# A change to a kernel

A Trainium2 kernel in raw Bass. Each change is traced through the code before it is run; then its result is given, and at the end why.

## The inputs

From the reference program:

~~~python
D_MODEL = 1024
BATCH = 1
SEQ = 256
DEPTH = 1
D_MIX = D_MODEL
HEAD_DIM = 64
MLSTM_HEADS = (D_MIX // 2) // HEAD_DIM
MOBA_HEADS = (D_MIX // 2) // HEAD_DIM
MLSTM_WIDTH = MLSTM_HEADS * HEAD_DIM
MOBA_WIDTH = MOBA_HEADS * HEAD_DIM
MLSTM_CHUNK = 128
CONV_WIDTH = 4
MOBA_BLOCK = 256
MOBA_TOPK = 3
MOBA_Q_CHUNK = 64
N_EXPERTS = 32
TOP_K = 4
D_FF = D_MODEL
SWIGLU_LIMIT = 7.0
SWIGLU_ALPHA = 1.702
PLE_DIM = 256
RMS_EPS = 1e-6
PROJ_COLS = 4 * MLSTM_WIDTH + 2 * MLSTM_HEADS + 3 * MOBA_WIDTH
kernel_name = "hymba_mlstm_moba_moe_block"
_drawn_inputs = setup_inputs
def setup_inputs(seed: int = 0) -> dict:
    key = jax.random.key(seed)
    ks = jax.random.split(key, 24)
    L = DEPTH
    def nrm(k, shape, scale):
        return jax.random.normal(k, shape, jnp.float32) * scale
    return {
        "x": nrm(ks[0], (BATCH, SEQ, D_MODEL), 1.0),
        "p": nrm(ks[1], (DEPTH, BATCH, SEQ, PLE_DIM), 1.0),
        "mix_norm_g": 1.0 + nrm(ks[2], (L, D_MODEL), 0.02),
        "w_in": nrm(ks[3], (L, D_MODEL, PROJ_COLS), D_MODEL ** -0.5),
        "conv_w": nrm(ks[4], (L, CONV_WIDTH, 2 * MLSTM_WIDTH), CONV_WIDTH ** -0.5),
        "conv_b": nrm(ks[5], (L, 2 * MLSTM_WIDTH), 0.02),
        "igate_b": nrm(ks[6], (L, MLSTM_HEADS), 0.1),
        "fgate_b": jnp.linspace(3.0, 6.0, MLSTM_HEADS, dtype=jnp.float32) + nrm(ks[7], (L, MLSTM_HEADS), 0.1),
        "mlstm_head_g": 1.0 + nrm(ks[8], (L, MLSTM_HEADS, HEAD_DIM), 0.02),
        "q_norm_g": 1.0 + nrm(ks[9], (L, HEAD_DIM), 0.02),
        "k_norm_g": 1.0 + nrm(ks[10], (L, HEAD_DIM), 0.02),
        "w_out": nrm(ks[11], (L, D_MIX, D_MODEL), D_MIX ** -0.5),
        "ffn_norm_g": 1.0 + nrm(ks[12], (L, D_MODEL), 0.02),
        "w_router": nrm(ks[13], (L, D_MODEL, N_EXPERTS), D_MODEL ** -0.5),
        "b_router": nrm(ks[14], (L, N_EXPERTS), 0.01),
        "w_gate_up": nrm(ks[15], (L, N_EXPERTS, D_MODEL, 2 * D_FF), D_MODEL ** -0.5),
        "b_gate_up": nrm(ks[16], (L, N_EXPERTS, 2 * D_FF), 0.02),
        "w_down": nrm(ks[17], (L, N_EXPERTS, D_FF, D_MODEL), D_FF ** -0.5),
        "b_down": nrm(ks[18], (L, N_EXPERTS, D_MODEL), 0.02),
        "ple_norm_g": 1.0 + nrm(ks[19], (L, D_MODEL), 0.02),
        "w_ple_gate": nrm(ks[20], (L, D_MODEL, D_MODEL), D_MODEL ** -0.5),
        "w_ple_proj": nrm(ks[21], (L, PLE_DIM, D_MODEL), PLE_DIM ** -0.5),
    }
def setup_inputs(seed=0):
    import zlib
    import numpy as np
    out = dict(_drawn_inputs(seed))
    spreads = {}
    factors = {'igate_b': 64.0,
     'q_norm_g': 4.822,
     'b_gate_up': 5.928,
     'b_down': 6.833,
     'ple_norm_g': 46.166}
    for name, (base, spread) in spreads.items():
        noise = np.random.default_rng([zlib.crc32(name.encode()), seed]).standard_normal(out[name].shape)
        drawn = base * np.exp(spread * noise) if base else spread * noise
        out[name] = __import__('jax').numpy.asarray(drawn.astype(out[name].dtype))
    for name, factor in factors.items():
        out[name] = (out[name] * factor).astype(out[name].dtype)
    return out
~~~

## The kernel

This version passes the check below. Parts that the changes do not touch are left out, as marked.

~~~python
from contextlib import ExitStack
import concourse.bass as bass
from concourse import mybir
F32 = mybir.dt.float32
I32 = mybir.dt.int32
U32 = mybir.dt.uint32
ALU = mybir.AluOpType
ACT = mybir.ActivationFunctionType
AX = mybir.AxisListType
P = 128
EPS = 1e-6
LIMIT = 7.0
# ... lines 13 to 18 left out
def hybrid_layer(nc, x, p, mix_norm_g, w_in, conv_w, conv_b, igate_b, fgate_b, mlstm_head_g, q_norm_g,
                 k_norm_g, w_out, ffn_norm_g, w_router, b_router, w_gate_up, b_gate_up, w_down, b_down,
                 ple_norm_g, w_ple_gate, w_ple_proj, out):
    S, D = x.shape[1:]
# ... lines 23 to 25 left out
    K = D // P
    TT = S // P
# ... lines 28 to 79 left out
    with ctx:
        def sb(name, shape, dt=F32):
            return ctx.enter_context(nc.sbuf_tensor(name, shape, dt))
        def sem(name):
            return ctx.enter_context(nc.semaphore(name))
        hu = ctx.enter_context(nc.psum_tensor("hu", [P, 4, NB], F32))
# ... lines 86 to 88 left out
        ident = sb("ident", [P, P])
# ... lines 90 to 105 left out
        early = arena[:, TT * D:]
        stat = sb("stat", [P, 64])
        keep = stat[:, 40:41]
# ... lines 109 to 140 left out
        gpart = num_xg[:, 0:S]
# ... lines 142 to 152 left out
        expo, dmat, smat = (early[:, i * 2 * TRI:(i + 1) * 2 * TRI].rearrange("p (a b) -> p a b", a=2) for i in range(3))
        decays = early[:, 0:2 * 2 * TRI].rearrange("p (a b) -> p a b", a=4)
        w_r = early[:, 6 * TRI + S:6 * TRI + 2 * S].rearrange("p (k e) -> p k e", k=K)
        before, ones = (early[:, 6 * TRI + 4 * S + i * P:6 * TRI + 4 * S + (i + 1) * P] for i in range(2))
        arow, mrow, negm, negmt, zrow = (early[0:H, 6 * TRI + i * S:6 * TRI + (i + 1) * S] for i in range(5))
        xg = num_xg[:, VX:VX + K * P].rearrange("p (k s) -> p k s", k=K)
        onehot = num_xg[:, NB:NB + S].rearrange("p (t e s) -> p t e s", t=TT, e=2)
        gatesT = num_xg[64:64 + E, NB + S:NB + 2 * S]
        ghot = early[:, 0:2 * S].rearrange("p (t e r s) -> p t e r s", t=TT, e=2, r=2)
        ghotT = early[:, 2 * S:4 * S].rearrange("p (e t) -> p e t", e=2)
        junk = early[:, 2816:2816 + NB]
        x2T = num_xg[:, 0:K * S].rearrange("p (t k s) -> p t k s", t=TT, k=K)
        lpart = early[:, 2048:2048 + S]
        eq = early[:, 2304:2304 + S].rearrange("p (t e k) -> p t e k", t=TT, e=E)
        xg0 = early[:, 2048:2048 + K * P].rearrange("p (k s) -> p k s", k=K)
        out_s = [num_xg[:, 0:NB], early[:, 4 * S:4 * S + NB]]
        pT = ple_s[:, TT - 1, D - NB:D].rearrange("p (k s) -> p k s", s=S)
        lin2 = ring[:, X3_SLOT, 0:TT * D].rearrange("p (t d) -> p t d", t=TT)
        y_junk = early[:, 2560:2560 + NB]
# ... lines 172 to 177 stand in the diff
        count_consts = sem("count_consts")
        x_loaded = [sem(f"x_loaded{t}") for t in range(TT)]
        wr_loaded = sem("wr_loaded")
        rows_loaded = sem("rows_loaded")
        mix_loaded = sem("mix_loaded")
# ... lines 183 to 189 stand in the diff
        wo_half = sem("wo_half")
        half_added = sem("half_added")
        total_ps = sem("total_ps")
        ring_full = [sem(f"ring_full{i}") for i in range(RING)]
        chunk_done = sem("chunk_done")
        job_ps = sem("job_ps")
        gpart_ps = sem("gpart_ps")
        gpart_ready = sem("gpart_ready")
        ss_ready = sem("ss_ready")
        sum_ready = sem("sum_ready")
        part_summed = sem("part_summed")
        root_warm = sem("root_warm")
        root_ready = sem("root_ready")
        rstd_ready = sem("rstd_ready")
        post_act = sem("post_act")
# ... lines 205 to 344 left out
        def done_job(j, ins):
            ins.then_inc(chunk_done if last_of_chunk(j) else job_ps, 1)
# ... lines 347 to 351 left out
        def selections(pair):
            return pair + 1 + (pair >= NEXT_PAIR)
        def gathers(pair):
            return 2 + 2 * selections(pair - 1) if pair else 2
        QUAD_BANKS = [hu[:, 2, :], hu[:, 3, :], po[:, 0, :], po[:, 1, :]]
        def moe_slot(m):
            return arena[:, 0:4096] if SLOT_OF[m] == X_SLOT else ring[:, SLOT_OF[m], :]
        def gated(expert):
            return num_xg[:, VX:VX + NB] if expert == E - 1 else early[:, 3072:3072 + NB]
        X3_BANKS = [po[:, 1, :], hu[:, 0, :], hu[:, 2, :], hu[:, 3, :]]
        LAST_BANKS = [aux[:, 0, :], aux[:, 1, :], hu[:, 1, :], po[:, 0, :]]
        FIN = [(0, 0, NB), (1, 0, NB), (2, 0, NB), (3, 0, NB // 2), (3, NB // 2, NB)]
        def fin_bank(q, lo, hi):
            return (po[:, 1, :] if lo else LAST_BANKS[q])[:, lo:hi]
        def out_bank(q, lo):
            return po[:, 0, :] if lo else hu[:, q, :]
# ... lines 368 to 373 stand in the diff
        def _(sp):
            sp.dma_start(xt[:, 0, :], x_src[:, 0, :]).then_inc(x_loaded[0], 16)
            def load(n, dst, src):
                if n >= 6:
                    sp.wait_ge(chunk_done, n - 6 + 1)
                sp.dma_start(dst, src).then_inc(ring_full[PRE_SLOT[n]], 16)
            for k, loaded in ((0, first_loaded), (2, second_loaded), (4, third_loaded)):
                sp.dma_start(slot(0, NB, K)[:, k:k + 2, :], w_in_k[:, k:k + 2, SECTIONS[0]:SECTIONS[0] + NB]).then_inc(loaded, 16)
            sp.dma_start(xt[:, 1, :], x_src[:, 1, :]).then_inc(x_loaded[1], 16)
            load(0, slot(0, NB, K)[:, 6:K, :], w_in_k[:, 6:K, SECTIONS[0]:SECTIONS[0] + NB])
            sp.wait_ge(zero_ready, 2)
            sp.dma_start(w_if[:, :, 0:2 * H], w_in_k[:, :, IG:IG + 2 * H]).then_inc(small_loaded, 16)
            for n in range(1, len(SECTIONS)):
                load(n, slot(n, NB, K), w_in_k[:, :, SECTIONS[n]:SECTIONS[n] + NB])
                if n == 5:
                    sp.dma_start(pt_in[:], p_src).then_inc(late_loaded, 16)
                    sp.dma_start(g_head[:], mlstm_head_g[0].rearrange("h d -> (h d)")
                                 .rearrange("(o n) -> o n", o=1).to_broadcast([P, W])).then_inc(late_loaded, 16)
                    sp.dma_start(g_perm[:], ffn_norm_g[0].rearrange("(q k) -> q k", k=K)).then_inc(late_loaded, 16)
                    sp.dma_start(brb[:], b_router.to_broadcast([P, E])).then_inc(late_loaded, 16)
# ... lines 394 to 400 left out
            sp.dma_start(negbc.rearrange("p h s -> p (h s)"), negm_d.rearrange("h s -> (h s)").rearrange("(o n) -> o n", o=1)
                         .to_broadcast([P, H * S])).then_inc(negbc_loaded, 16)
# ... lines 403 to 504 left out
        def _(pool):
# ... lines 506 to 509 left out
            g.memset(ident[:], 0.0).then_inc(zero_ready, 1)
            g.memset(sel_part[:], 0.0).then_inc(zero_ready, 1)
            pool.wait_ge(zero_ready, 4)
            g.affine_select(out=ident[:], in_=ident[:], compare_op=ALU.not_equal, fill=1.0, base=0,
# ... lines 514 to 538 left out
            def mask_decay(h):
                pool.wait_ge(dmat_ready, h + 1)
                d = decays[:, h % 4, :].rearrange("p (b s) -> p b s", b=3)[:, 0:3:2, :]
                g.tensor_tensor(d, d, tri[:].rearrange("p (o s) -> p o s", o=1).to_broadcast([P, 2, P]),
                                ALU.mult).then_inc(dmask_ready, 1)
            def head_squares(grp):
                pool.wait_ge(post_step, POST * grp + 4)
                c = grp * S
                g.tensor_tensor(hm[:, :, W + c:W + c + S], hm[:, :, c:c + S], hm[:, :, c:c + S], ALU.mult)\
                 .then_inc(post_sq, 1)
            def output_gain(tt):
                pool.wait_ge(og_ready, tt + 1)
                g.tensor_tensor(og[:, tt, :], og[:, tt, :], g_head[:], ALU.mult).then_inc(ogg_ready, 1)
# ... lines 552 to 568 left out
            g.tensor_tensor(w_r[:], w_r[:], cols[:, :, 9:10].to_broadcast([P, K, E]), ALU.mult).then_inc(wr_ready, 1)
        @block.tensor
        def _(pe):
            mm = nc.tensor.matmul
# ... lines 573 to 584 left out
            def job(j):
                n = JOB_CHUNK[j]
                bank = hu[:, j % 2, :]
                if j >= 2:
                    evacuated(j - 2)
                if JOB_CHUNK[j - 1] != n:
                    wait_chunk(pe, n)
                if j < J_QK or j >= J_V:
                    tt = j % 2
                    for k in range(K):
                        last = mm(bank, hT[:, k, tt * P:(tt + 1) * P], slot(n, NB, K)[:, k, :],
                                  start=(k == 0), stop=(k == K - 1))
                else:
                    ct = (j - J_QK) % 4
                    for k in range(K):
                        last = mm(bank[:, 0:S], slot(n, NB, K)[:, k, ct * P:(ct + 1) * P], hT[:, k, :],
                                  start=(k == 0), stop=(k == K - 1))
                done_job(j, last)
            def w_out_part(q, ks, lo=0, hi=NB):
                tt, b = divmod(q, HALVES)
                bank = out_bank(q, lo)
                for k in ks:
                    n = CHUNK_WO_B if k >= 4 else CHUNK_WO_A
                    last = mm(bank[:, lo:hi], mixT[:, k, tt * P:(tt + 1) * P],
                              slot(n, D, 4)[:, k % 4, b * NB + lo:b * NB + hi], start=(k == 4), stop=(k == 3))
                return last
            def keep_warm(bank, count):
                for j in range(count):
                    tr(bank[:, j % 4 * P:(j % 4 + 1) * P], ident[:], ident[:])
            pe.wait_ge(zeros_ready, 1)
            for j in range(7):
                mm(hu[:, 1, j % 4 * P:(j % 4 + 1) * P], zeros, zeros, start=True, stop=True)
            pe.wait_ge(const_ready, 2)
            def raw_transposes(tt):
                pe.wait_ge(x_loaded[tt], 16)
                for k in range(K):
                    last = tr(QUAD_BANKS[2 * tt + k // 4][:, (k % 4) * P:(k % 4 + 1) * P], xt[:, tt, k:D:K], ident[:])
                    if k % 4 == 3:
                        last.then_inc(xT_ps, 1)
            def raw_job(tt, ks):
                for k in ks:
                    last = mm(hu[:, tt, :], rawT[:, k, tt * P:(tt + 1) * P], slot(0, NB, K)[:, k, :], start=(k == 0),
                              stop=(k == K - 1), skip_group_check=True)
                return last
            raw_transposes(0)
            for k in range(4):
                pe.wait_ge(hT_act, k + 1)
                if k == 0:
                    pe.wait_ge(first_loaded, 16)
                elif k == 2:
                    pe.wait_ge(second_loaded, 16)
                raw_job(0, [k])
            pe.wait_ge(hT_dve, 1)
            pe.wait_ge(third_loaded, 16)
            raw_job(0, range(4, 6))
# ... lines 640 to 649 stand in the diff
            for k in range(K):
                c = 32 * (k % 4)
                last = mm(aux[c:c + 32, 1, 0:S], w_if[:, k, :], rawT[:, k, :], start=(k < 4), stop=(k >= 4),
                          skip_group_check=True)
            last.then_inc(gpart_ps, 1)
            pe.wait_ge(rows_loaded, 16 * 8)
# ... lines 656 to 668 stand in the diff
                    pe.wait_ge(bqT_ready, i - 1)
                elif i == 0:
                    pe.wait_ge(gate_step, GATE_STEPS)
                for j in range(4):
                    last = tr(aux[:, i % 2, j * P:(j + 1) * P], normed[:, i % 2, j * P:(j + 1) * P], ident[:])
                last.then_inc(normT_ps, 1)
# ... lines 675 to 687 stand in the diff
            job(5)
            def head_rows(h):
                return slice(DH * (h % 2), DH * (h % 2) + DH)
            def moba_scores(i):
                if i == 0:
                    pe.wait_ge(bqT_ready, 4)
                else:
                    pe.wait_ge(bias_ready, 2 * i)
                for tt, (lo, hi) in enumerate(((0, P), (P, TRI))):
                    for h in (2 * i, 2 * i + 1):
                        r = head_rows(h)
                        q, k = bqT[r, h // 2, :], bqT[r, 4 + h // 2, :]
                        last = mm(po[:, h % 2, lo:hi], q[:, tt * P:(tt + 1) * P], k[:, 0:hi - lo], start=True, stop=True)
                last.then_inc(bscore_ps, 1)
            def moba_transposes(h):
# ... lines 703 to 708 left out
                for b in range(3):
                    last = tr((aux[:, 0, :] if h % 2 else hu[:, 2, :])[:, b * P:(b + 1) * P],
                              smat[:, h % 2, b * P:(b + 1) * P], ident[:])
                last.then_inc(pnT_ps, 1)
            def moba_values(i):
# ... lines 714 to 719 left out
                for tt, (lo, hi) in enumerate(((0, S), (S, TRI))):
                    for h in (2 * i, 2 * i + 1):
                        last = mm(bank[head_rows(h), tt * P:S], vb[:, tt, h * DH:(h + 1) * DH], dmat[:, h % 2, lo:hi],
# ... lines 723 to 725 left out
            for i in range(H // 2):
                job(J_QK + 2 * i)
                if i:
                    moba_values(i - 1)
                job(J_QK + 2 * i + 1)
# ... lines 731 to 734 left out
            def mlstm_scores(i):
# ... lines 736 to 741 left out
                for lo in (0, P):
                    for h in (2 * i, 2 * i + 1):
                        r = head_rows(h)
                        q, k = qkT[r, h // 2, :], qkT[r, 4 + h // 2, :]
                        last = mm(po[:, h % 2, 2 * lo:2 * lo + S - lo], k[:, lo:lo + P], q[:, lo:S], start=True, stop=True)
                last.then_inc(mscore_ps, 1)
            def mlstm_num(h):
# ... lines 749 to 757 left out
                mm(bank[:, 0:n], s[:, 0:P], vx[:, 0, h, :], start=True, stop=True)
                mm(bank[:, n:2 * n], s[:, P:S], vx[:, 0, h, :], start=True, stop=False)
                mm(bank[:, n:2 * n], s[:, S:TRI], vx[:, 1, h, :], start=False, stop=True).then_inc(num_ps, 1)
            def output_transposes(grp, bank):
                pe.wait_ge(hm_ready, grp + 1)
                for j in range(2):
                    for tt in range(TT):
                        c = grp * S + j * P
                        last = tr(bank[:, j * S + tt * P:j * S + (tt + 1) * P], hm[:, tt, c:c + P], ident[:])
                last.then_inc(hmT_ps, 1)
            job(J_V)
            moba_values(H // 2 - 1)
            job(J_V + 1)
            mlstm_scores(0)
            job(J_O)
# ... lines 773 to 775 left out
            job(J_O + 1)
# ... lines 777 to 803 left out
            def quad_transposes(q, bank, js=range(4)):
                for j in js:
                    last = tr(bank[:, j * P:(j + 1) * P], quad(xt, q)[:, j * P:(j + 1) * P], ident[:])
                last.then_inc(xq_ps, 1)
            def logit_parts(tt, ks=range(K)):
                for k in ks:
                    c = 32 * (k % 4)
                    last = mm(aux[c:c + E, tt, 0:P], w_r[:, k, :], x2T[:, tt, k, :], start=(k < 4),
                              stop=(k >= 4), skip_group_check=True)
                return last
            def logits(tt):
                pe.wait_ge(lpart_ready, tt + 1)
                mm(aux[:, tt, P:P + E], lpart[:, tt * P:(tt + 1) * P], sel_part[:], start=True, stop=True).then_inc(logit_ps, 1)
            def gather_part(tt, ks):
                for k in ks:
                    last = mm(hu[:, 2 + k // 4, (k % 4) * P:(k % 4 + 1) * P], h2[:, tt, k * P:(k + 1) * P],
# ... lines 820 to 822 left out
            def counts_here():
# ... lines 824 to 826 left out
                mm(po[:, 0, 0:E], before[:], mask[:, 0, :], start=True, stop=True).then_inc(pos_ps, 1)
            def totals(tt):
                return mm(po[:, 0, 2 * E:3 * E], ones[:], mask[:, tt, :], start=(tt == 0), stop=(tt == 1), skip_group_check=True)
# ... lines 830 to 856 left out
            mm(po[:, 1, 0:E], ones[:], mask[:, 0, :], start=True, stop=False, skip_group_check=True)
# ... lines 858 to 863 left out
            mm(po[:, 1, 0:E], before[:], mask[:, 1, :], start=False, stop=True, skip_group_check=True).then_inc(pos_ps, 1)
# ... lines 865 to 870 left out
            def gather_half(c, bank):
                for k in range(4 * c, 4 * c + 4):
                    for tt in range(TT):
                        last = mm(bank[:, (k % 4) * P:(k % 4 + 1) * P], h2[:, tt, k * P:(k + 1) * P],
                                  onehot[:, tt, :, :].rearrange("p e s -> p (e s)"), start=(tt == 0), stop=(tt == TT - 1))
                last.then_inc(xg_ps, 1)
            def scatter_expert(q, e, bank, more=False):
                tt, n = divmod(q, HALVES)
                r = slice(n * SLOTS, (n + 1) * SLOTS)
                return mm(bank, ghotT[r, e, tt * P:(tt + 1) * P], out_s[e][r, :], start=(e == 0), stop=(e == 1 and not more))
            def scatter(tt, biases):
# ... lines 882 to 884 left out
                if biases:
                    for n in range(HALVES):
                        last = mm(aux[:, n, :], gatesT[:, tt * P:(tt + 1) * P], bias[64:64 + E, n * NB:(n + 1) * NB],
                                  start=False, stop=True)
                last.then_inc(scatter_ps, 1)
            def embedding_transposes():
                pe.wait_ge(late_loaded, LATE)
                for k in range(PLE // P):
                    for tt in range(TT):
                        last = tr(aux[:, 1, k * S + tt * P:k * S + tt * P + P], pt_in[:, tt, k * P:(k + 1) * P], ident[:])
                last.then_inc(pT_ps, 1)
            def ple(q):
                tt, n = divmod(q, HALVES)
                for k in range(PLE // P):
                    last = mm(aux[:, n, :], pT[:, k, tt * P:(tt + 1) * P], w_pp[:, k, n * NB:(n + 1) * NB],
                              start=(k == 0), stop=(k == PLE // P - 1))
                last.then_inc(ple_ps, 1)
            def expert_rows(part, expert):
                return sel_part[32 * part:32 * part + E, expert:expert + 1].to_broadcast([E, SLOTS])
            def up_bias(e, expert, first):
                for b in range(2):
                    for n in range(HALVES):
                        mm(hu[n * SLOTS:(n + 1) * SLOTS, 2 * e + b, :], expert_rows(b, expert),
                           bias[32 * b:32 * b + E, n * NB:(n + 1) * NB], start=first, stop=False, skip_group_check=True)
            def up_block(e, rows_of, w, k, first, halves=range(2)):
                for b in halves:
                    for n in range(HALVES):
                        o = k % 2 * 2 * D + b * D + n * NB
                        last = mm(hu[n * SLOTS:(n + 1) * SLOTS, 2 * e + b, :], rows_of[:, k, e * SLOTS:(e + 1) * SLOTS],
                                  w[:, o:o + NB], start=first, stop=(k == K - 1), skip_group_check=True)
                return last
            def act_transposes(expert):
                for f in range(4):
                    last = tr(po[:, 1, f * P:(f + 1) * P], gated(expert)[:, f:NB:4], ident[:])
                last.then_inc(actT_ps, 1)
            def gate_rows():
                for tt in range(TT):
                    last = mm(aux[64:64 + E, 0, tt * P:(tt + 1) * P], gates[:, tt, :], ident[:], start=True, stop=True)
                last.then_inc(gatesT_ps, 1)
            def ghot_transposes():
                for e in range(2):
                    for tt in range(TT):
                        last = tr(po[:, 1, e * S + tt * P:e * S + (tt + 1) * P],
                                  ghot[:, tt, e, :, :].rearrange("p r s -> p (r s)"), ident[:])
                last.then_inc(ghotT_ps, 1)
            def down_rows(expert, h, w, bank, fs):
                for f in fs:
                    for n in range(HALVES):
                        o = f * D + n * NB
                        actT = gated(expert).rearrange("p (f s) -> p f s", s=P)
                        last = mm(bank[n * SLOTS:(n + 1) * SLOTS, :], actT[:, f, h * SLOTS:(h + 1) * SLOTS], w[:, o:o + NB],
# ... lines 936 to 1091 left out
            for q, lo, hi in FIN:
                tt, n = divmod(q, HALVES)
                for k in range(K):
# ... lines 1095 to 1100 left out
                    last = mm(fin_bank(q, lo, hi), x3T[:, k, tt * P:(tt + 1) * P],
# ... lines 1102 to 1107 left out
        def _(dve):
            v = nc.vector
            v.memset(zeros, 0.0).then_inc(zeros_ready, 1)
            def rstd(i):
                dve.wait_ge(root_ready, i + 1)
                v.reciprocal(stat[:, 16 + i:17 + i], stat[:, 8 + i:9 + i]).then_inc(rstd_ready, 1)
                dve.wait_ge(rstd_ready, i + 1)
                return stat[:, 16 + i:17 + i]
            v.memset(keep, 0.0).then_inc(keep_ready, 1)
            dve.wait_ge(mix_loaded, 16)
            for tt in range(TT):
                dve.wait_ge(xT_ps, 2 * tt + 2)
                v.tensor_tensor(rawT[:, 4:K, tt * P:(tt + 1) * P], QUAD_BANKS[2 * tt + 1].rearrange("p (k t) -> p k t", k=4),
                                g_mix[:, 4:K].rearrange("p (k o) -> p k o", o=1).to_broadcast([P, 4, P]), ALU.mult)\
                 .then_inc(hT_dve, 1)
                rstd(tt)
            def scaled(tt):
                r = slice(tt * P, (tt + 1) * P)
# ... lines 1126 to 1143 stand in the diff
                v.tensor_reduce(ss, sq_junk[:, i % 2 * W:(i % 2 + 1) * W].rearrange("p (h d) -> p h d", h=H), AX.X, ALU.add).then_inc(nstat, 1)
                dve.wait_ge(nroot, i + 1)
                v.reciprocal(small[:, 3 * H:4 * H], small[:, 2 * H:3 * H]).then_inc(nstat, 1)
                dve.wait_ge(nstat, 2 * i + 2)
                if i >= 2:
                    dve.wait_ge(normT_ps, i - 1)
                out = normed[:, i % 2, :].rearrange("p (h d) -> p h d", h=H)
                q = hu[:, i % 2, :].rearrange("p (h d) -> p h d", h=H)
                inv = small[:, 3 * H:4 * H].rearrange("p (h o) -> p h o", o=1).to_broadcast([P, H, DH])
                if i < TT:
                    v.scalar_tensor_tensor(out=out, in0=q, scalar=stat[:, 16 + i:17 + i], in1=inv, op0=ALU.mult, op1=ALU.mult)\
                     .then_inc(normed_ready, 1)
                else:
                    v.tensor_tensor(out, q, inv, ALU.mult).then_inc(normed_ready, 1)
            def normed_transposed(i):
                dve.wait_ge(normT_ps, i + 1)
                j, tt = 4 * (i // 2), i % 2
                v.tensor_scalar(bqT[:, j:j + 4, tt * P:(tt + 1) * P],
                                aux[:, i % 2, :].rearrange("p (j t) -> p j t", j=4),
# ... lines 1163 to 1168 stand in the diff
            def gate(ins):
                n[0] += 1
                ins.then_inc(gate_step, 1)
                dve.wait_ge(gate_step, n[0])
            gate(v.tensor_scalar(fpre, aux[0:H, 0, S:2 * S], fg_bias[:, 0:1], None, ALU.add))
            gate(v.tensor_scalar(fneg, fpre, -1.0, None, ALU.mult))
            gate(v.tensor_tensor(fneg, fneg, fpre, ALU.min))
            gate(v.tensor_scalar(fpre, fpre, 0.0, None, ALU.min))
            dve.wait_ge(gate_act, 2)
            gate(v.tensor_tensor(fpre, fpre, fln, ALU.subtract))
            gate(v.tensor_tensor_scan(blog, zrow[:], fpre, 0.0, ALU.add, ALU.add))
            gate(v.scalar_tensor_tensor(out=arow[:], in0=aux[0:H, 0, 0:S], scalar=ig_bias[:, 0:1], in1=blog,
                                        op0=ALU.add, op1=ALU.subtract))
            gate(v.tensor_tensor_scan(mrow[:], zrow[:], arow[:], 0.0, ALU.add, ALU.max))
            gate(v.tensor_scalar(negm[:], mrow[:], -1.0, None, ALU.mult))
# ... lines 1184 to 1190 stand in the diff
                    dve.wait_ge(gcol_ps, 1)
                    v.tensor_copy(acol[:].rearrange("p t h -> p (t h)"), hu[:, 2, 0:TT * H]).then_inc(acol_ready, 1)
            normed_transposed(3)
            def moba_max(h):
                dve.wait_ge(bscore_ps, h // 2 + 1)
                slope = 2.0 ** (-8.0 * (h + 1) / H)
                b = expo[:, h % 2, :]
                v.scalar_tensor_tensor(out=b, in0=dist[:], scalar=slope, in1=po[:, h % 2, 0:TRI],
                                       op0=ALU.mult, op1=ALU.add).then_inc(bias_ready, 1)
                dve.wait_ge(bias_ready, h + 1)
                v.tensor_reduce(negmax[:, h % 2, 0:1], b[:, 0:P], AX.X, ALU.max, negate=True).then_inc(bmax_ready, 1)
                v.tensor_reduce(negmax[:, h % 2, 1:2], b[:, P:TRI], AX.X, ALU.max, negate=True).then_inc(bmax_ready, 1)
            dve.wait_ge(const_ready, CONSTS)
            def normalised(h):
                dve.wait_ge(prob_ready, 2 * h + 2)
                inv = small[:, 48 + 2 * (h % 2):50 + 2 * (h % 2)]
                v.reciprocal(inv, psum_[:, h % 2, :]).then_inc(binv_ready, 1)
                dve.wait_ge(binv_ready, h + 1)
                for tt, (lo, hi) in enumerate(((0, P), (P, TRI))):
                    v.tensor_scalar(smat[:, h % 2, lo:hi], smat[:, h % 2, lo:hi], inv[:, tt:tt + 1], None,
                                    ALU.mult).then_inc(pn_ready, 1)
            def convolved(h):
                wait_job(dve, J_QK + h)
                src = hu[:, h % 2, 0:S]
                v.tensor_scalar(qkT[:, h, :], src, cols[:, h, 5:6], cols[:, h, 6:7], ALU.mult, ALU.add)\
                 .then_inc(conv_step, 1)
                for back in range(1, CONV):
                    dve.wait_ge(conv_step, CONV * h + back)
                    v.scalar_tensor_tensor(out=qkT[:, h, back:S], in0=src[:, 0:S - back],
                                           scalar=cols[:, h, 5 - back:6 - back], in1=qkT[:, h, back:S],
                                           op0=ALU.mult, op1=ALU.add).then_inc(conv_step, 1)
# ... lines 1222 to 1245 left out
            def mlstm_output(grp):
# ... lines 1247 to 1249 left out
                def wide(c):
                    return st(c).rearrange("p t (h o) -> p t h o", o=1).to_broadcast([P, TT, 4, DH])
# ... lines 1252 to 1257 left out
                step(v.scalar_tensor_tensor(out=st(0), in0=den, scalar=-1.0, in1=den, op0=ALU.mult, op1=ALU.max))
                step(v.tensor_tensor(st(0), st(0), emc[:, :, heads], ALU.max))
                step(v.reciprocal(st(1), st(0)))
                step(v.tensor_tensor(h4, num[:, :, heads, 0:DH], wide(1), ALU.mult))
# ... lines 1262 to 1265 left out
                step(v.tensor_tensor(h4, h4, wide(4), ALU.mult))
                dve.wait_ge(ogg_ready, TT)
                h3, g3 = (b[:, :, grp * S:(grp + 1) * S] for b in (hm, og))
                v.tensor_tensor(h3, h3, g3, ALU.mult).then_inc(hm_ready, 1)
# ... lines 1270 to 1275 left out
            def tile_sum(tt):
# ... lines 1277 to 1281 left out
                v.tensor_tensor(stat[:, 2 + tt:3 + tt], stat[:, first:first + 1], stat[:, c + 1:c + 2], ALU.add).then_inc(sum_ready, 1)
            def part_sum():
                dve.wait_ge(ss_ready, TT + 4)
                v.tensor_tensor(stat[:, 38:39], stat[:, 26:27], stat[:, 39:40], ALU.add).then_inc(part_summed, 1)
            def route_tile(tt):
                dve.wait_ge(logit_ps, tt + 1)
                routed(v.scalar_tensor_tensor(out=lg[:, tt, :], in0=aux[:, tt, P:P + E],
                                              scalar=stat[:, 16 + TT + tt:17 + TT + tt], in1=brb[:],
                                              op0=ALU.mult, op1=ALU.add))
                routed(v.max(top[:, tt, :], lg[:, tt, :]))
                routed(v.max_index(topi[:, tt, :], top[:, tt, :], lg[:, tt, :]))
                routed(v.tensor_tensor(eq[:, tt, :, :],
                                       iota_e[:].rearrange("p (e o) -> p e o", o=1).to_broadcast([P, E, TOP_K]),
                                       topi[:, tt, 0:TOP_K].rearrange("p (o k) -> p o k", o=1).to_broadcast([P, E, TOP_K]),
                                       ALU.is_equal))
                v.tensor_reduce(mask[:, tt, :], eq[:, tt, :, :], AX.X, ALU.add).then_inc(mask_ready, 1)
                v.tensor_scalar(stat[:, 32 + tt:33 + tt], top[:, tt, 0:1], -1.0, None, ALU.mult).then_inc(negtop_ready, 1)
            def positions(tt):
                dve.wait_ge(pos_ps, tt + 1)
                dve.wait_ge(mask_ready, tt + 1)
                routed(v.scalar_tensor_tensor(out=posm[:, tt, 0:E], in0=po[:, tt, 0:E],
                                              scalar=1.0, in1=mask[:, tt, :], op0=ALU.add, op1=ALU.mult))
            def selection(tt):
                v.tensor_tensor(onehot[:, tt, :, :], iota_s[:].rearrange("p (b s) -> p b s", b=1).to_broadcast([P, 2, SLOTS]),
                                posm[:, tt, 0:2].rearrange("p (e o) -> p e o", o=1).to_broadcast([P, 2, SLOTS]),
# ... lines 1307 to 1316 left out
            def weighted_scores(h):
# ... lines 1318 to 1321 left out
                v.scalar_tensor_tensor(out=smat[:, h % 2, :], in0=po[:, h % 2, 0:TRI], scalar=DH ** -0.5,
                                       in1=decays[:, h % 4, :], op0=ALU.mult, op1=ALU.mult).then_inc(smat_ready, 1)
# ... lines 1324 to 1351 left out
            def one_hot(first):
                v.tensor_tensor(onehot, iota_s[:].rearrange("p (a b s) -> p a b s", a=1, b=1).to_broadcast([P, TT, 2, SLOTS]),
                                posm[:, :, first].rearrange("p t (e o) -> p t e o", o=1).to_broadcast([P, TT, 2, SLOTS]),
# ... lines 1355 to 1363 left out
            def gathered(count, banks, rows_of):
                for c in range(2):
                    dve.wait_ge(xg_ps, count + (c + 1))
                    v.tensor_tensor(rows_of[:, 4 * c:4 * c + 4, :], banks[:, c, :].rearrange("p (k s) -> p k s", k=4),
                                    g_perm[:, 4 * c:4 * c + 4].rearrange("p (k o) -> p k o", o=1).to_broadcast([P, 4, P]),
                                    ALU.mult).then_inc(xg_ready, 1)
            gathered(0, hu[:, 2:4, :], xg0)
            dve.wait_ge(route_exp, TT)
            routed(v.tensor_tensor(gates[:], gates[:], mask[:], ALU.mult))
            routed(v.tensor_reduce(stat[:, 34:36], gates[:], AX.X, ALU.add))
            routed(v.reciprocal(stat[:, 36:38], stat[:, 34:36]))
            for tt in range(TT):
                v.tensor_scalar(gates[:, tt, :], gates[:, tt, :], stat[:, 36 + tt:37 + tt], None, ALU.mult)\
# ... lines 1377 to 1384 left out
            with dve.Fori(0, npass) as ps:
                for pair in range(PAIRS):
                    pairs = ps * PAIRS
                    experts = ps * (2 * PAIRS)
                    def gated_selection():
                        for tt in range(TT):
                            for e in range(2):
                                n = 2 * pair + e
                                last = v.tensor_scalar(ghot[:, tt, e, :, :],
                                                       iota_s[:].rearrange("p (r s) -> p r s", r=1).to_broadcast([P, 2, SLOTS]),
                                                       posm[:, tt, n:n + 1], gates[:, tt, n:n + 1], ALU.is_equal, ALU.mult)
                        last.then_inc(ghot_ready, 1)
                    def activation(e):
# ... lines 1398 to 1406 left out
                        v.tensor_tensor(glu, glu, hu[:, 2 * e, :], ALU.mult).then_inc(gated_ready, 1)
                        dve.wait_ge(lin_ready, experts + (n + 1))
                        dve.wait_ge(gated_ready, experts + (n + 1))
                        v.scalar_tensor_tensor(out=glu, in0=lin, scalar=1.0, in1=glu,
                                               op0=ALU.add, op1=ALU.mult).then_inc(act_ready, 1)
# ... lines 1412 to 1421 left out
                    if pair == 1:
                        dve.wait_ge(keep_ready, ps * 2 + 1)
                        for tt in range(TT):
                            dve.wait_ge(x_loaded[tt], ps * 16 + 16)
                            dve.wait_ge(scatter_ps, ps * (TT * ROUNDS) + (tt + 1))
                            for n in range(HALVES):
                                q = tt * HALVES + n
                                v.scalar_tensor_tensor(out=quad(xt, q), in0=quad(xt, q), scalar=keep, in1=aux[:, n, :],
                                                       op0=ALU.mult, op1=ALU.add).then_inc(base_done, 1)
                            for n in range(HALVES):
# ... lines 1432 to 1435 left out
                                v.scalar_tensor_tensor(out=xq, in0=x2, scalar=stat[:, 8 + TT + tt:9 + TT + tt], in1=xq,
                                                       op0=ALU.mult, op1=ALU.add).then_inc(y_done, 1)
# ... lines 1438 to 1459 left out
                v.memset(stat[:, 8 + TT:8 + 2 * TT], 0.0).then_inc(keep_ready, 1)
# ... lines 1461 to 1465 left out
            def quad_columns(q):
                dve.wait_ge(xq_ps, QUADS + q + 2)
                for j in range(4):
                    k = 4 * (q % HALVES) + j
                    v.tensor_scalar(x3T[:, k, q // HALVES * P:(q // HALVES + 1) * P], X3_BANKS[q][:, j * P:(j + 1) * P],
                                    cols[:, k, 1:2], None, ALU.mult).then_inc(hT_dve, 1)
            for tt in range(TT):
                quad_columns(2 * tt + 1)
            for tt in range(TT):
                dve.wait_ge(ss_ready, 3 * TT + HALVES * (tt + 1) + 1)
                c = 28 + 2 * tt
                v.tensor_tensor(stat[:, 4 + tt:5 + tt], stat[:, c:c + 1], stat[:, c + 1:c + 2], ALU.add).then_inc(sum_ready, 1)
                rstd(2 * TT + tt)
            for i, (q, lo, hi) in enumerate(FIN):
# ... lines 1480 to 1482 left out
                v.tensor_tensor(quad(xs, q)[:, lo:hi], quad(lin2, q)[:, lo:hi], quad(ple_s, q)[:, lo:hi], ALU.mult)\
# ... lines 1484 to 1487 left out
        def _(act):
            a = nc.scalar
            def root(i, src, wait):
                if wait:
                    act.wait_ge(sum_ready, i - 1)
                a.activation(stat[:, 8 + i:9 + i], src, ACT.Sqrt, scale=1.0 / D, bias=eps_t[:]).then_inc(root_ready, 1)
# ... lines 1494 to 1504 left out
                    act.dma_start(rows[r:r + 1, c * DH:(c + 1) * DH], g).then_inc(rows_loaded, 16)
            act.dma_start(rows[9:10, :], ffn_norm_g).then_inc(rows_loaded, 16)
            def raw_half(tt):
                act.wait_ge(xT_ps, 2 * tt + 1)
                for k in range(4):
                    a.activation(rawT[:, k, tt * P:(tt + 1) * P], QUAD_BANKS[2 * tt][:, k * P:(k + 1) * P], ACT.Copy,
                                 scale=g_mix[:, k:k + 1]).then_inc(hT_act, 1)
            def row_root(tt):
                act.wait_ge(x_loaded[tt], 16)
                if tt:
                    act.wait_ge(ss_ready, tt)
                a.activation(sq_junk[:], xt[:, tt, :], ACT.Square, accum_out=stat[:, tt:tt + 1]).then_inc(ss_ready, 1)
                act.wait_ge(ss_ready, tt + 1)
                root(tt, stat[:, tt:tt + 1], False)
            act.wait_ge(mix_loaded, 16)
# ... lines 1520 to 1526 stand in the diff
                if i >= 2:
                    act.wait_ge(nstat, 2 * (i - 2) + 1)
                sq = sq_junk[:, i % 2 * W:(i % 2 + 1) * W]
                if i < TT:
                    act.wait_ge(rstd_ready, i + 1)
                    a.activation(sq, hu[:, i % 2, :], ACT.Square, scale=stat[:, 16 + i:17 + i]).then_inc(sq_ready, 1)
                else:
# ... lines 1534 to 1540 stand in the diff
                    a.activation(fln, fln, ACT.Ln, bias=1.0).then_inc(gate_act, 1)
            act.wait_ge(gcol_ps, 1)
            act.dma_start(negm_d, negm).then_inc(negm_stored, 16)
            a.activation(emc[:].rearrange("p t h -> p (t h)"), hu[:, 3, 0:TT * H], ACT.Exp).then_inc(emc_ready, 1)
            for tt in range(TT):
                wait_job(act, J_VB + tt)
                a.copy(vb[:, tt, :], hu[:, tt, :]).then_inc(vb_ready, 1)
            def moba_exp(h):
                act.wait_ge(bmax_ready, 2 * h + 2)
                if h >= 2:
                    act.wait_ge(pnT_ps, h - 1)
                for tt, (lo, hi) in enumerate(((0, P), (P, TRI))):
                    a.activation(smat[:, h % 2, lo:hi], expo[:, h % 2, lo:hi], ACT.Exp, bias=negmax[:, h % 2, tt:tt + 1],
                                 accum_out=psum_[:, h % 2, tt:tt + 1]).then_inc(prob_ready, 1)
            def moba_pair(i):
                act.wait_ge(bo_ps, i + 1)
# ... lines 1557 to 1616 left out
            def quad_squares(q, col, buf):
                act.wait_ge(ss_ready, TT + col - 24 + (col >= 28))
                a.activation(buf, quad(xt, q), ACT.Square, accum_out=stat[:, col:col + 1]).then_inc(ss_ready, 1)
# ... lines 1620 to 1627 left out
            def tile_h2(tt):
                act.wait_ge(rstd_ready, TT + tt + 1)
                a.activation(h2[:, tt, :].rearrange("p (k q) -> p k q", k=K), xt[:, tt, :].rearrange("p (q k) -> p k q", k=K),
                             ACT.Copy, scale=stat[:, 16 + TT + tt:17 + TT + tt]).then_inc(xs_ready, 1)
# ... lines 1632 to 1634 left out
            def last_squares(col, lo, hi, count):
                act.wait_ge(ss_ready, count)
                a.activation(junk[:, 0:hi - lo], quad(xt, QUADS - 1)[:, lo:hi], ACT.Square, accum_out=stat[:, col:col + 1])\
# ... lines 1638 to 1644 left out
            root(TT, stat[:, 2:3], True)
# ... lines 1646 to 1658 left out
            root(TT + 1, stat[:, 3:4], True)
            logit_rows(1)
            tile_h2(1)
            for tt in range(TT):
                act.wait_ge(negtop_ready, tt + 1)
                a.activation(gates[:, tt, :], lg[:, tt, :], ACT.Exp, bias=stat[:, 32 + tt:33 + tt]).then_inc(route_exp, 1)
# ... lines 1665 to 1727 left out
            for tt in range(TT):
                root(2 * TT + tt, stat[:, 4 + tt:5 + tt], True)
            for i, (q, lo, hi) in enumerate(FIN):
                tt = q // HALVES
                act.wait_ge(rstd_ready, 2 * TT + tt + 1)
                act.wait_ge(fin_ps, i + 1)
                a.activation(quad(lin2, q)[:, lo:hi], fin_bank(q, lo, hi), ACT.Sigmoid,
                             scale=stat[:, 16 + 2 * TT + tt:17 + 2 * TT + tt]).then_inc(fin_sig, 1)
# ... lines 1736 to 1738 left out
def kernel(**inputs):
# ... lines 1740 to 1744 left out
    for name in _INS:
        a = np.ascontiguousarray(inputs[name])
        arrays[f"in_{name}"] = a
        args.append(nc.dram_tensor(f"in_{name}", a.shape, mybir.dt.from_np(a.dtype), kind="ExternalInput").ap())
    args.append(nc.dram_tensor("out_x", inputs["x"].shape, F32, kind="ExternalOutput").ap())
# ... lines 1750 to 1752 left out
~~~

## The check

Each version is built for the chip and then run in the instruction-level simulator with its race detector on. The run must end, and the outputs must be finite and agree with the reference within bounds. A version can fail by a data race, a semaphore race, a deadlock, NaN or inf, wrong values, a read of memory that it has not written, or a refusal by the build. The simulator fills memory that was never written with NaN and refuses most reads of bytes that still belong to an earlier tile. The race detector takes semaphore waits and drains, with what follows from them, as order. Queue order serves between TensorE's matmuls and transposes, except in the row-tile case below; on another engine it does not order a compute instruction's write after an earlier compute instruction's read, whatever the distance. It also counts as data races, when nothing orders them, two engines on one PSUM bank and 32-partition quadrant, reads included; two matmuls from different row tiles of one tiling mode into one bank and quadrant; and two Pool instructions in which different Q7 cores both read or both write the same 16 partitions, the cores being counted from each operand's start partition. A wait on an engine's compute instruction covers its earlier compute instructions. Most reads of SBUF or PSUM bytes last written under another tensor's name are refused, padding included.

## Change 1, to the kernel above

~~~diff
--- before.py
+++ after.py
@@ -172,6 +172,7 @@
         x3T = ring[:, X3_SLOT, TT * D:TT * D + K * S].rearrange("p (k s) -> p k s", k=K)
         zeros = early[:, 0:P]
         sq_junk = early[:, 2 * S:2 * S + D]
+        scales = early[:, 6 * S:7 * S]
         const_ready = sem("const_ready")
         zero_ready = sem("zero_ready")
         zeros_ready = sem("zeros_ready")
@@ -183,7 +184,8 @@
         first_loaded = sem("first_loaded")
         second_loaded = sem("second_loaded")
         third_loaded = sem("third_loaded")
-        rowb_ps = sem("rowb_ps")
+        scales_stored = sem("scales_stored")
+        scales_loaded = sem("scales_loaded")
         small_loaded = sem("small_loaded")
         late_loaded = sem("late_loaded")
         wo_ps = sem("wo_ps")
@@ -368,6 +370,7 @@
         def quad(buf, q):
             return buf[:, q // HALVES, (q % HALVES) * NB:(q % HALVES + 1) * NB]
         xt_d = nc.dram_tensor("xt_scratch", (P, TT, D), F32).ap()
+        scale_d = nc.dram_tensor("scale_scratch", (TT, P), F32).ap()
         negm_d = nc.dram_tensor("negm_scratch", (H, S), F32).ap()
         block = ctx.enter_context(nc.Block())
         @block.sync
@@ -640,10 +643,6 @@
             raw_transposes(1)
             wait_chunk(pe, 0)
             done_job(0, raw_job(0, range(6, K)))
-            for tt in range(TT):
-                pe.wait_ge(rstd_ready, tt + 1)
-                last = mm(hu[:, 3, tt * P:(tt + 1) * P], stat[:, 16 + tt:17 + tt].to_broadcast([P, P]), ident[:], start=True, stop=True)
-            last.then_inc(rowb_ps, 1)
             pe.wait_ge(hT_act, 8)
             pe.wait_ge(hT_dve, 2)
             pe.wait_ge(small_loaded, 16 * 3)
@@ -656,13 +655,12 @@
             for k in range(K):
                 last = tr(hu[:, 2, k * ROWS:(k + 1) * ROWS], rows[:, k * P:(k + 1) * P], ident[0:ROWS, 0:ROWS])
             last.then_inc(cols_ps, 1)
-            raw_job(1, range(0, 2))
+            done_job(1, raw_job(1, range(K)))
             pe.wait_ge(gpart_ready, 2)
             pe.wait_ge(const_ready, 6)
             for gi in range(2):
                 last = mm(aux[0:H, 0, gi * S:(gi + 1) * S], sel_part[:, gi * H:(gi + 1) * H], gpart, start=True, stop=True)
             last.then_inc(gate_ps, 1)
-            done_job(1, raw_job(1, range(2, K)))
             def norm_transposes(i):
                 pe.wait_ge(normed_ready, i + 1)
                 if i >= 2:
@@ -675,13 +673,13 @@
             pe.wait_ge(xs_ready, TT)
             job(2)
             norm_transposes(0)
+            job(3)
+            norm_transposes(1)
             pe.wait_ge(cols_ready, 1)
             for c, src in enumerate((arow, negmt)):
                 for tt in range(TT):
                     last = tr(hu[:, 2 + c, tt * H:(tt + 1) * H], src[:, tt * P:(tt + 1) * P], ident[0:H, 0:H])
             last.then_inc(gcol_ps, 1)
-            job(3)
-            norm_transposes(1)
             job(4)
             norm_transposes(2)
             norm_transposes(3)
@@ -1126,18 +1124,18 @@
                 dve.wait_ge(hT_act, 4 * tt + 4)
                 dve.wait_ge(hT_dve, tt + 1)
                 v.tensor_tensor(hT[:, :, r], rawT[:, :, r],
-                                hu[:, 3, r].rearrange("p (o t) -> p o t", o=1).to_broadcast([P, K, P]), ALU.mult)\
+                                scales[:, r].rearrange("p (o t) -> p o t", o=1).to_broadcast([P, K, P]), ALU.mult)\
                  .then_inc(xs_ready, 1)
-            dve.wait_ge(rowb_ps, 1)
-            scaled(0)
             dve.wait_ge(gpart_ps, 1)
             v.tensor_copy(gpart, aux[:, 1, 0:S]).then_inc(gpart_ready, 1)
-            dve.wait_ge(gpart_ready, 1)
-            v.tensor_tensor(gpart, gpart, hu[:, 3, 0:S], ALU.mult).then_inc(gpart_ready, 1)
             dve.wait_ge(cols_ps, 1)
             v.tensor_copy(cols[:].rearrange("p k r -> p (k r)"), hu[:, 2, 0:K * ROWS]).then_inc(cols_ready, 1)
-            scaled(1)
             dve.wait_ge(cols_ready, 1)
+            dve.wait_ge(scales_loaded, 16)
+            dve.wait_ge(gpart_ready, 1)
+            v.tensor_tensor(gpart, gpart, scales, ALU.mult).then_inc(gpart_ready, 1)
+            for tt in range(TT):
+                scaled(tt)
             def normed_half(i):
                 ss = small[:, 0:H]
                 dve.wait_ge(sq_ready, i + 1)
@@ -1163,6 +1161,8 @@
                                 cols[:, 0, 7 + i // 2:8 + i // 2], DH ** -0.5 if i < 2 else 1.0,
                                 ALU.mult, ALU.mult).then_inc(bqT_ready, 1)
             normed_half(0)
+            normed_half(1)
+            normed_transposed(0)
             dve.wait_ge(gate_ps, 1)
             dve.wait_ge(const_ready, 7)
             n = [0]
@@ -1184,7 +1184,7 @@
             gate(v.scalar_tensor_tensor(out=negmt[:], in0=mrow[:], scalar=-1.0, in1=blog,
                                         op0=ALU.mult, op1=ALU.subtract))
             assert n[0] == GATE_STEPS
-            for i in range(1, 4):
+            for i in range(2, 4):
                 normed_half(i)
                 normed_transposed(i - 1)
                 if i == 1:
@@ -1520,7 +1520,12 @@
             raw_half(0)
             row_root(0)
             row_root(1)
+            act.wait_ge(rstd_ready, TT)
+            act.dma_start(scale_d.rearrange("t p -> p t"), stat[:, 16:16 + TT]).then_inc(scales_stored, 16)
             raw_half(1)
+            act.wait_ge(scales_stored, 16)
+            act.dma_start(scales, scale_d.rearrange("t p -> (t p)").rearrange("(o n) -> o n", o=1).to_broadcast([P, S]))\
+               .then_inc(scales_loaded, 16)
             act.wait_ge(root_warm, 1)
             for i in range(4):
                 wait_job(act, J_NORM + i)
@@ -1534,7 +1539,7 @@
                     a.activation(sq, hu[:, i % 2, :], ACT.Square).then_inc(sq_ready, 1)
                 act.wait_ge(nstat, 2 * i + 1)
                 a.activation(small[:, 2 * H:3 * H], small[:, 0:H], ACT.Sqrt, scale=1.0 / DH, bias=eps_t[:]).then_inc(nroot, 1)
-                if i == 0:
+                if i == 1:
                     act.wait_ge(gate_step, 3)
                     a.activation(fln, fneg, ACT.Exp).then_inc(gate_act, 1)
                     act.wait_ge(gate_act, 1)
~~~

### Trace

1. The hunks in order.
- Names: `scales = early[:, 6*S:7*S]` is added (S=256, columns 1536 to 1792). Semaphore `rowb_ps` goes; `scales_stored` and `scales_loaded` come; DRAM `scale_d` of shape (2, 128) comes.
- PE: the two broadcast matmuls into `hu[:, 3, :]` go. `raw_job(1)` becomes one piece, ahead of the gate matmuls.
- PE: `job(3)` and `norm_transposes(1)` move ahead of the `gcol_ps` transposes into `hu[:, 2:4]`.
- DVE: `scaled` and the gpart multiply read `scales`; both `scaled` calls come last.
- DVE: `normed_half(1)` and `normed_transposed(0)` move ahead of the gate chain.
- DVE: the later loop becomes `range(2, 4)`, its body unchanged.
- ACT: a store to `scale_d`, then a broadcast load into `scales`.
- ACT: the Exp/Ln branch moves from `i == 0` to `i == 1`.

2. Is the store ordered after its source? `act.wait_ge(rstd_ready, TT)` wants 2. `rstd(tt)` increments `rstd_ready` on each reciprocal into `stat[:, 16 + i]`, so 2 means columns 16 and 17 are written. The second needs `xT_ps` at 4, hence `raw_transposes(1)`. On PE that stands behind `hT_act` 1 to 4 (`raw_half(0)`, which ACT issues before this wait), `hT_dve` 1, and loads. `root_ready` 2 comes from `row_root(1)`, also issued before the wait. No cycle at this point.

3. Is the load ordered after the store? The Trainium skill says a DMA that reads what an earlier DMA wrote must wait for that DMA's completion semaphore, whatever queue they share. `act.wait_ge(scales_stored, 16)` does that, and DVE's `dve.wait_ge(scales_loaded, 16)` precedes both reads of `scales`. The index order agrees: `scale_d` holds t-major rows, flattened to 256 values, so column tt*128+p holds the scale of token p of tile tt, which is what `hu[:, 3, r]` held.

4. Do the bytes of `scales` clash with neighbours? `zeros` is columns 0 to 128, `sq_junk` is 512 to 1536, and `arow` begins at 6*TRI=2304 for TRI=384. Columns 1536 to 1792 lie between them. `dmat` and `decays` cover them later; the waits of those first writers are partly left out, so that part stays open, though both readers of `scales` precede the later phases on DVE.

5. Removed matmuls: who waited on `rowb_ps`? Only the DVE wait that is also removed. The bank `hu[:, 3, :]` is then not written until `negmt` is transposed there, after `cols_ready`. The `gpart` multiply now has in0 and in1 in SBUF, both starting at partition 0, which is legal. Its wait of `gpart_ready` 1 is kept.

6. `raw_job(1, range(K))` runs after `hT_act` 8 and `hT_dve` 2, waited earlier on PE, so all of rawT exists. It writes `hu[:, 1, :]`, where the warm-up matmuls wrote earlier on the same queue. PE then waits `gpart_ready` 2, issues the gate matmuls into `aux[0:H, 0, :]`, and raises `gate_ps`. Nothing blocks there.

7. Now the moved DVE calls. The DVE order becomes `normed_half(0)`, `normed_half(1)`, `normed_transposed(0)`, `dve.wait_ge(gate_ps, 1)`, then the ten `gate(...)` steps. Counting them: fpre add, fneg, fneg min, fpre min, fpre subtract, blog scan, arow, mrow, negm, negmt. That is 10, matching the assert on `GATE_STEPS`.

8. `normed_half(0)` needs `sq_ready` 1 and `nroot` 1. ACT at i=0 squares, waits `nstat` 1, takes the root, and with the branch moved goes on to i=1. `normed_half(1)` needs `sq_ready` 2; ACT at i=1 waits `rstd_ready` 2 and job J_NORM+1, then squares, waits `nstat` 3, and raises `nroot` to 2. Both halves can finish: `normed_ready` reaches 2. ACT then waits `gate_step` 3.

9. `normed_transposed(0)` begins with `dve.wait_ge(normT_ps, i + 1)`, so `normT_ps` must reach 1. Who raises it? Only `norm_transposes(0)` on PE, by `last.then_inc(normT_ps, 1)`. What stands before that increment? `pe.wait_ge(normed_ready, i + 1)`, met at 1, and then, for i=0, `elif i == 0: pe.wait_ge(gate_step, GATE_STEPS)`. That branch is untouched by the diff, and it asks for `gate_step` at 10.

10. Who raises `gate_step`? The helper `gate`, called on DVE only after `normed_transposed(0)`. DVE is held at `normT_ps` 1 with `gate_step` 0. PE is held at `gate_step` 10 with `normT_ps` 0. ACT is held at `gate_step` 3. Could a printed call of `gate` lie earlier? `def gate` itself stands after the moved call, and `n = [0]` with it. Could some other `normT_ps` increment exist? The semaphore belongs to `norm_transposes`, and calls 1 to 3 sit behind call 0 on the PE queue. The cycle closes on every schedule.

11. A second fault in the loop hunk. `for i in range(2, 4)` keeps `if i == 1:`, which holds `dve.wait_ge(gcol_ps, 1)` and the copy into `acol` with `acol_ready`. The trips are i=2 and i=3, so the branch is dead and `acol` is not written here. Its readers are in left-out lines; either a wait on `acol_ready` would hang or `acol` would be read unwritten. It is met later than step 10.

12. The remaining move: `job(3)` ahead of the gcol transposes. It writes `hu[:, 1, :]` while the transposes write banks 2 and 3; `norm_transposes(1)` writes `aux[:, 1, :]` and needs `normed_ready` 2. No new blocking is seen there, though PE does not get that far.

13. Weighing: the wait cycle of step 10 is certain and comes before the dead `acol` branch, which matters only afterwards. No earlier race appeared in steps 2 to 6. The forecast is that DVE, PE and ACT stop together before the gate chain, a deadlock.

Verdict before the run: it deadlocks (chance of passing: 2 in 100).

### Result

The version was refused by the build.

~~~text
ValueError: Your last dimension for scale_scratch ap.ap=[[1, 128], [128, 2]] isn't contiguous! This results in O(n) DMAs for 1 element each. Fix or silence with `dma_start(..., allow_slow_non_contiguous=True)` or `with nc.allow_non_contiguous_dma(reason=...)`, which add [1, 1] padding
  line 1755, in kernel: hybrid_layer(nc, *args)
  line 1487, in hybrid_layer: @block.scalar
  line 1524, in _: act.dma_start(scale_d.rearrange("t p -> p t"), stat[:, 16:16 + TT]).then_inc(scales_stored, 16)
~~~

## Trying a fix

The build refuses the store on line 1524. `scale_d` has shape (TT, P) = (2, 128), so `scale_d.rearrange("t p -> p t")` steps 1 over 128 partitions and 128 over 2 values: the message's `[[1, 128], [128, 2]]`. The added ACT store set this off. Keeping t-major order would only move the stride to a load, so a repair has to keep both DMAs contiguous: `scale_d` becomes (P, TT), `scales` holds p*2+t, and DVE reads a t-major view.

Two faults found by the trace are mended too. Step 10's cycle goes when `normed_transposed(0)` follows the gate chain, which must stop reading `aux[0:H, 0, :]` before PE overwrites that bank. Step 11's dead branch becomes `i == 2`. Weakening PE's `gate_step` wait instead would expose that bank.

~~~diff
--- before.py
+++ after.py
@@ -174,4 +174,5 @@
         sq_junk = early[:, 2 * S:2 * S + D]
         scales = early[:, 6 * S:7 * S]
+        tile_scales = scales.rearrange("p (q t) -> p t q", t=TT)
         const_ready = sem("const_ready")
         zero_ready = sem("zero_ready")
@@ -371,5 +372,5 @@
             return buf[:, q // HALVES, (q % HALVES) * NB:(q % HALVES + 1) * NB]
         xt_d = nc.dram_tensor("xt_scratch", (P, TT, D), F32).ap()
-        scale_d = nc.dram_tensor("scale_scratch", (TT, P), F32).ap()
+        scale_d = nc.dram_tensor("scale_scratch", (P, TT), F32).ap()
         negm_d = nc.dram_tensor("negm_scratch", (H, S), F32).ap()
         block = ctx.enter_context(nc.Block())
@@ -1125,5 +1126,5 @@
                 dve.wait_ge(hT_dve, tt + 1)
                 v.tensor_tensor(hT[:, :, r], rawT[:, :, r],
-                                scales[:, r].rearrange("p (o t) -> p o t", o=1).to_broadcast([P, K, P]), ALU.mult)\
+                                tile_scales[:, tt:tt + 1, :].to_broadcast([P, K, P]), ALU.mult)\
                  .then_inc(xs_ready, 1)
             dve.wait_ge(gpart_ps, 1)
@@ -1134,5 +1135,6 @@
             dve.wait_ge(scales_loaded, 16)
             dve.wait_ge(gpart_ready, 1)
-            v.tensor_tensor(gpart, gpart, scales, ALU.mult).then_inc(gpart_ready, 1)
+            gpart_t = gpart.rearrange("p (t q) -> p t q", t=TT)
+            v.tensor_tensor(gpart_t, gpart_t, tile_scales, ALU.mult).then_inc(gpart_ready, 1)
             for tt in range(TT):
                 scaled(tt)
@@ -1163,5 +1165,4 @@
             normed_half(0)
             normed_half(1)
-            normed_transposed(0)
             dve.wait_ge(gate_ps, 1)
             dve.wait_ge(const_ready, 7)
@@ -1185,8 +1186,9 @@
                                         op0=ALU.mult, op1=ALU.subtract))
             assert n[0] == GATE_STEPS
+            normed_transposed(0)
             for i in range(2, 4):
                 normed_half(i)
                 normed_transposed(i - 1)
-                if i == 1:
+                if i == 2:
                     dve.wait_ge(gcol_ps, 1)
                     v.tensor_copy(acol[:].rearrange("p t h -> p (t h)"), hu[:, 2, 0:TT * H]).then_inc(acol_ready, 1)
@@ -1522,8 +1524,8 @@
             row_root(1)
             act.wait_ge(rstd_ready, TT)
-            act.dma_start(scale_d.rearrange("t p -> p t"), stat[:, 16:16 + TT]).then_inc(scales_stored, 16)
+            act.dma_start(scale_d, stat[:, 16:16 + TT]).then_inc(scales_stored, 16)
             raw_half(1)
             act.wait_ge(scales_stored, 16)
-            act.dma_start(scales, scale_d.rearrange("t p -> (t p)").rearrange("(o n) -> o n", o=1).to_broadcast([P, S]))\
+            act.dma_start(scales, scale_d.rearrange("p t -> (p t)").rearrange("(o n) -> o n", o=1).to_broadcast([P, S]))\
                .then_inc(scales_loaded, 16)
             act.wait_ge(root_warm, 1)
~~~

Both DMA sides now end in a unit step, and the view at step 2 returns token p of tile tt. DVE finishes ten gate steps before waiting for `normT_ps` 1; PE then passes `norm_transposes(1)` on `normed_ready` 2 and raises `gcol_ps` before `job(4)`. The reuse of `small` is ordered through `nstat` 3 and `nroot` 2. What remains is left-out storage that may overlap `scales` or `normed[:, 1, :]` during the gate chain, and waits inside `evacuated`; a pass is more likely than not. Chance of passing: 76 in 100.

The patched version passed the check.

The run confirms that the build accepts the contiguous store and load and that the waits complete; the patched version was not run on a chip. The patch cures the fault for the check. It gives up `normed_transposed(0)` ahead of the gate chain, while `normed_half(1)` stays ahead. No run tested the reordering hunks alone. "would only move the stride to a load" is false: one store per row of a (TT, P) `scale_d` needs no strided load. Nor does a repair have to keep both DMAs contiguous to be built: the message names a flag that lets the strided store through.

## Why change 1 failed

The rule that decides is the builder's, known from the message: in raw Bass, as here, a DMA whose last dimension is not contiguous, as the message puts it, is refused unless the slow form is asked for by name. The Trainium skill's DMA page gives the reason, since such a dimension lowers to one descriptor per element. Before the change no such store existed: the scales reached every partition through a matmul into PSUM.

On a chip. The build refuses this version, so no program exists and nothing reaches a chip.

The trace in hindsight. Step 3 fell short, though what it states of order and index holds. It recorded that "`scale_d` holds t-major rows" and never wrote out the store's access pattern, though the printed `(TT, P)` and `"t p -> p t"` were enough to question the last dimension.

Step 4 also errs: `smat`, columns 1536 to 2304, covers `scales`; `dmat` and `decays` end at 1536. For `moba_exp`, a printed writer of `smat` on ACT, the overlap closes in print: it waits on `bmax_ready`, which DVE raises after all three reads of `scales` (the `gpart` multiply and two `scaled` calls).

The cycle of steps 9 and 10 stands on the printed lines but was not run, because the build stops first. Step 13's forecast of a deadlock was therefore false as the result: no wait is ever reached. The patched version has neither that cycle, since `normed_transposed(0)` follows the gate steps, nor step 11's dead branch, since `range(2, 4)` reaches `if i == 2:`.

To carry over. When a change adds a DMA, write out the step and count of every dimension on both sides and check that the last is contiguous, or that the slow form is asked for by name. Do this before tracing semaphores, since the builder otherwise refuses it before anything runs.
